# A change to a kernel

A Trainium2 kernel in raw Bass. Each change is traced through the code before it is run; then its result is given, and at the end why.

## The inputs

From the reference program:

~~~python
D_MODEL = 1024
BATCH = 1
SEQ = 512
DEPTH = 1
GRID_W = 64
CTX_LEN = 256
ATTN_HEADS = 4
ATTN_QK_DIM = 64
ATTN_V_DIM = 2 * ATTN_QK_DIM
ATTN_WIDTH = ATTN_HEADS * ATTN_V_DIM
QKV_WIDTH = 3 * ATTN_WIDTH
AXIS_DIM = ATTN_QK_DIM // 2
ROPE_THETA = 10000.0
Q_BLOCK = 128
POOL_WIDTH = D_MODEL - ATTN_WIDTH
POOL_WINDOWS = (2, 4, 8, 16)
N_POOL_GROUPS = len(POOL_WINDOWS)
POOL_GROUP = POOL_WIDTH // N_POOL_GROUPS
IN_WIDTH = QKV_WIDTH + POOL_WIDTH
N_EXPERTS = 64
TOP_K = 8
N_GROUPS = 8
TOPK_GROUPS = 4
EXPERT_DIM = 256
SHARED_DIM = 256
ROUTED_SCALE = 2.5
EXPERT_BLOCK = 256
EPS = 1e-6
kernel_name = "hybrid_diffattn_pool_moe_dit_layer"
_drawn_inputs = setup_inputs
def setup_inputs(seed: int = 0) -> dict:
    key = jax.random.key(seed)
    ks = jax.random.split(key, 32)
    f32 = jnp.float32
    L, D, E, F, FS = DEPTH, D_MODEL, N_EXPERTS, EXPERT_DIM, SHARED_DIM
    def nrm(k, shape, scale=1.0):
        return jax.random.normal(k, shape, f32) * scale
    def gain(k, shape, s=0.05):
        return 1.0 + s * jax.random.normal(k, shape, f32)
    return {
        "x": nrm(ks[0], (BATCH, SEQ, D)),
        "c": nrm(ks[1], (BATCH, D)),
        "ctx": nrm(ks[2], (BATCH, CTX_LEN, D)),
        "c_ctx": nrm(ks[3], (D,)),
        "w_ada": nrm(ks[4], (L, D, 6 * D), D ** -0.5),
        "b_ada": nrm(ks[5], (L, 6 * D), 0.01),
        "g_pre_mix": gain(ks[6], (L, D)),
        "g_post_mix": gain(ks[7], (L, D)),
        "g_pre_ffn": gain(ks[8], (L, D)),
        "g_post_ffn": gain(ks[9], (L, D)),
        "w_in": nrm(ks[10], (L, D, IN_WIDTH), D ** -0.5),
        "lambda_q1": nrm(ks[11], (L, ATTN_QK_DIM), 0.1),
        "lambda_k1": nrm(ks[12], (L, ATTN_QK_DIM), 0.1),
        "lambda_q2": nrm(ks[13], (L, ATTN_QK_DIM), 0.1),
        "lambda_k2": nrm(ks[14], (L, ATTN_QK_DIM), 0.1),
        "g_subln": gain(ks[15], (L, ATTN_V_DIM)),
        "w_pool": nrm(ks[16], (L, N_POOL_GROUPS, POOL_GROUP, POOL_GROUP), POOL_GROUP ** -0.5),
        "b_pool": nrm(ks[17], (L, POOL_WIDTH), 0.01),
        "pool_scale": gain(ks[18], (L, POOL_WIDTH), 0.1),
        "w_out": nrm(ks[19], (L, D, D), D ** -0.5),
        "w_router": nrm(ks[20], (L, D, E), D ** -0.5),
        "router_bias": nrm(ks[21], (L, E), 0.01),
        "w_e_gate": nrm(ks[22], (L, E, D, F), D ** -0.5),
        "w_e_up": nrm(ks[23], (L, E, D, F), D ** -0.5),
        "w_e_down": nrm(ks[24], (L, E, F, D), F ** -0.5),
        "w_sh_gate": nrm(ks[25], (L, D, FS), D ** -0.5),
        "w_sh_up": nrm(ks[26], (L, D, FS), D ** -0.5),
        "w_sh_down": nrm(ks[27], (L, FS, D), FS ** -0.5),
    }
def setup_inputs(seed=0):
    import zlib
    import numpy as np
    out = dict(_drawn_inputs(seed))
    spreads = {}
    factors = {}
    for name, (base, spread) in spreads.items():
        noise = np.random.default_rng([zlib.crc32(name.encode()), seed]).standard_normal(out[name].shape)
        drawn = base * np.exp(spread * noise) if base else spread * noise
        out[name] = __import__('jax').numpy.asarray(drawn.astype(out[name].dtype))
    for name, factor in factors.items():
        out[name] = (out[name] * factor).astype(out[name].dtype)
    return out
~~~

## The kernel

This version passes the check below. Parts that the changes do not touch are left out, as marked.

~~~python
from contextlib import ExitStack
import concourse.bass as bass
import numpy as np
from concourse import mybir
F32 = mybir.dt.float32
F32R = mybir.dt.float32r
I32 = mybir.dt.int32
U32 = mybir.dt.uint32
ALU = mybir.AluOpType
ACT = mybir.ActivationFunctionType
AX = mybir.AxisListType.X
P = 128
D = 1024
KD = D // P
T = 512
NT = T // P
CTX = 256
NC_ = CTX // P
KEYS = CTX + T
NKEY = KEYS // P
HEADS = 4
E = 64
TOPK = 8
F = 256
FJ = F // P
GRID_W = 64
EPS = 1e-6
LAM_INIT = 0.2
SCALE = 64 ** -0.5
ROUTED_SCALE = 2.5
WINDOWS = (2, 4, 8, 16)
FAR = 8192.0
NE = E + 1
SUB = 64
MAXB = 128
CW = KD * F
EW = 3 * CW
IOTA = 128
MAGIC = 12582912.0
PAD = 8
TP = T + 2 * PAD
NB = 6
C_ID = 0
C_EPS = C_ID + P
FIRST = C_EPS + 1
C_TRI = FIRST
C_ONE = C_TRI + P
C_IOTA = C_ONE + P
C_JLT = C_IOTA + IOTA
C_TOK = C_JLT + 64
C_U = C_TOK + NT
C_HALF = C_U + 1
C_LO = C_HALF + 1
C_FAC = C_LO + P
C_QUART = C_FAC + 64
NCONST = C_QUART + 1
# ... lines 57 to 86 left out
def build(nc, a, hbuf, sums, out):
    with ExitStack() as ctx:
        def sb(name, shape, dt=F32):
            return ctx.enter_context(nc.sbuf_tensor(name, shape, dt))
        def sem(name):
            return ctx.enter_context(nc.semaphore(name))
        xres = sb("xres", [P, NT, D])
        cst = sb("cst", [P, NCONST])
# ... lines 95 to 99 left out
        slot_idx = sb("slot_idx", [P, 136], I32)
        gidx = sb("gidx", [P, 2, 2], I32)
        sidx = sb("sidx", [P, 2], I32)
        slot_w = sb("slot_w", [P, 136])
# ... lines 104 to 107 left out
        with ExitStack() as first:
            def sb1(name, shape, dt=F32):
                return first.enter_context(nc.sbuf_tensor(name, shape, dt))
# ... lines 111 to 115 left out
        with ExitStack() as second:
            def sb2(name, shape, dt=F32):
                return second.enter_context(nc.sbuf_tensor(name, shape, dt))
# ... lines 119 to 121 left out
        with ExitStack() as third:
            def sb3(name, shape, dt=F32):
                return third.enter_context(nc.sbuf_tensor(name, shape, dt))
            acc = sb3("acc", [P, 2, NT, D])
            fscr = sb3("fscr", [P, D])
        psum = ctx.enter_context(nc.psum_tensor("psum", [P, 4096], F32))
        pp = [psum[:, 1024 * i:1024 * i + 1024] for i in range(4)]
# ... lines 129 to 145 left out
        pT = heads[:, 5120:7168].rearrange("p (g t) -> p g t", g=4)
        vv = heads[:, 7168:10240].rearrange("p (c n) -> p c n", c=NKEY)
        raw = rows[:, 0:1024].rearrange("p (b t) -> p b t", b=2)
        swp = rows[:, 1024:1536]
# ... lines 150 to 158 left out
        hTt = [r.rearrange("p (k t) -> p k t", k=KD)
               for r in (rope[:, 0:1024], heads[:, 7168:8192], heads[:, 8192:9216], heads[:, 9216:10240])]
        oall = ring[:, 22528:24576].rearrange("p (t h n) -> p t h n", t=NT, h=HEADS)
        poolT = actT[:, 0:2048].rearrange("p (g t) -> p g t", g=4)
        headT = actT[:, 2048:3072].rearrange("p (b h q) -> p b h q", b=2, h=HEADS)
        arow = rows[:, :].rearrange("p (r n) -> p r n", r=4)
        w_r = actT[:, 3072:3584].rearrange("p (k e) -> p k e", k=KD)
        kept = heads[:, 6144:7168]
        sct = kept[:, 0:256].rearrange("p (c e) -> p c e", c=NT)
        selt = kept[:, 256:512].rearrange("p (c e) -> p c e", c=NT)
        rt = heads[:, 0:1280].rearrange("p (s n) -> p s n", s=5)
        m8 = heads[:, 1280:1536]
        tnb = heads[:, 1536:1792]
        lsum = actT[:, 5952:5984].rearrange("p (u s) -> p u s", s=2)
        rl = actT[:, 5984:6016].rearrange("p (u s) -> p u s", s=2)
        ratio = actT[:, 6016:6032]
        nmx = actT[:, 6032:6036].rearrange("p (b s) -> p b s", b=2)
        mx = actT[:, 6104:6108].rearrange("p (b s) -> p b s", b=2)
        gsub8 = actT[:, 6038:6039]
        wk = kept[:, 864:896]
        e8 = kept[:, 896:928]
        posm = kept[:, 512:768].rearrange("p (c e) -> p c e", c=NT)
        p8 = kept[:, 768:800]
        sblk = kept[:, 800:832]
        nslo = kept[:, 832:864]
        pick = [heads[:, 3072 * i:3072 * i + 1024].rearrange("p (k q) -> p k q", k=TOPK) for i in range(2)]
        place2 = [heads[:, 3072 * i + 1024:3072 * i + 3072].rearrange("p (k v b) -> p k v b", k=TOPK, v=2)
                  for i in range(2)]
        weq = heads[:, 3072:5120].rearrange("p (c k e) -> p c k e", c=NT, k=TOPK)
        slot_g = cst[:, C_TRI:C_TRI + 2 * 136].bitcast(I32)
        vraw = rows[:, 1024:1024 + MAXB]
        xT = rows[:, 0:1024].rearrange("p (b k q) -> p b k q", b=2, k=KD)
        ysb = rows[:, 1024:2048].rearrange("p (b n) -> p b n", b=2)
        ysh = [hTt[i].rearrange("p k t -> p (k t)") for i in range(NT - 1)]
        ysh.append(cur_d[:].rearrange("p j n -> p (j n)"))
        sg_sh = rows[:, 2048:2304]
        hmid_sh = rows[:, 2304:2560]
        hT_sh = rows[:, 2560:3072].rearrange("p (b j q) -> p b j q", b=2, j=FJ)
        sg = rows[:, 2048:2176]
# ... lines 198 to 282 left out
        s_hrs = sem("h_rms")
        s_h = sem("h_ready")
        s_htp = sem("h_transposed")
        s_hte0 = sem("hT_evacuated")
        s_lg = sem("router_logits")
        s_lge = sem("router_exponentials")
        s_sel = sem("selection")
        s_e8 = sem("experts_in_order")
        s_wq = sem("scores_of_selected")
        s_wkr = sem("weights_summed")
        s_slo = sem("places_in_block")
        s_pick = sem("place_onehots")
        s_sh_st = [sem(f"shared_rows_stored{i}") for i in range(NT)]
        s_rk = sem("ranks")
        s_bt = sem("block_columns")
        s_btr = sem("block_rows")
        s_tab = sem("block_table")
        s_gi = sem("gather_indices_set")
        s_si = sem("scatter_indices_set")
        s_clr = sem("first_blocks_cleared")
        s_ab = sem("slot_onehots")
        s_tm = sem("slot_table_products")
        s_idx = sem("slot_table_kept")
        s_cgu = sem("gate_up_copied")
        s_cdn = sem("down_copied")
        s_gt = [sem(f"gathered{i}") for i in range(2)]
        s_xte = sem("block_transposed")
        s_raw = sem("slot_tokens_kept")
        s_sel2 = sem("slot_tokens_by_quarter")
        s_gu = sem("gate_up")
# ... lines 313 to 330 left out
        NSMALL = 8
        HALF_ROWS = (4, 6, 7, 9, 11, 12, 14, 16)
        UNITS = NT * HEADS
        OUT_POOL = [(j, n) for j in range(HEADS, KD) for n in range(2)]
        def kp(w, n):
            return w.rearrange("(p k) n -> p k n", k=n)
        @block.sync
        def _(sp):
# ... lines 339 to 381 left out
            def arrived(n):
                sp.wait_ge(s_wl[n % NB], 48 * (n // NB + 1))
                sp.sem_inc(s_w, 1)
# ... lines 385 to 411 left out
            for n in range(NB, NE):
# ... lines 413 to 415 left out
                else:
                    if n == NB + 1:
                        sp.wait_ge(s_tab, 1)
                    sp.wait_ge(s_dn, sp.value_load(ltab[0:1, n - NB - 1:n - NB], min_val=NT + 2, max_val=MAXB + NT + 1))
                load(n)
            for n in range(NE - 2, NE):
# ... lines 422 to 431 left out
        def _(pool):
            pool.wait_ge(s_ad2, 1)
            pool.dma_start(rope[:], a["rope"]).then_inc(s_rot, 16)
            pool.dma_start(cst[:, FIRST:], a["consts"][:, FIRST:]).then_inc(s_small, 16)
            with nc.allow_non_contiguous_dma(reason="three short vectors as columns"):
                pool.dma_start(gsub, a["g_subln"][0].rearrange("(p k) -> p k", k=1)).then_inc(s_small, 16)
# ... lines 438 to 453 left out
            def gather(b, q, set_by):
                pool.wait_ge(s_gi, set_by)
                pool.sem_inc(s_pgo, 1)
                for s in range(2):
                    pool.indirect_dma_start(xg[:, q, 256 * s:256 * s + 256], None, hrows,
                                            bass.IndirectOffsetOnAxis(gidx[:, q, s:s + 1].bitcast(U32), 0),
                                            bounds_check=4 * T - 1, oob_is_err=False).then_inc(s_gt[q], 16)
            def scatter(b, q, first=False):
                pool.wait_ge(s_si, 1 if first else b + 3)
                pool.sem_inc(s_pgo, 1)
                pool.indirect_dma_start(srows[q], bass.IndirectOffsetOnAxis(sidx[:, q:q + 1].bitcast(U32), 0),
                                        ysb[:, q, :], None, bounds_check=2 * T - 1, oob_is_err=False,
                                        compute_op=ALU.add).then_inc(s_scat[q], 16)
            pool.wait_ge(s_poolout, 4)
            pool.memset(xg[:], 0.0).then_inc(s_clr, 1)
            def score_of_selected(t):
                pool.wait_ge(s_e8, t + 1)
                pool.tensor_tensor(weq[:, t], weq[:, t], sct[:, t:t + 1, :].to_broadcast([P, TOPK, E]), ALU.mult)\
                    .then_inc(s_wq, 1)
# ... lines 473 to 504 left out
        def _(act):
            order = [0]
            def then(ins):
                order[0] += 1
                ins.then_inc(s_ca, 1)
                act.wait_ge(s_ca, order[0])
            act.dma_start(c2[:, 0, :], a["c"][0].rearrange("(p k) -> p k", k=KD)).then_inc(s_c, 16)
            act.dma_start(c2[:, 1, :], a["c_ctx"].rearrange("(p k) -> p k", k=KD)).then_inc(s_c, 16)
            act.dma_start(cst[:, 0:FIRST], a["consts"][:, 0:FIRST]).then_inc(s_cst, 16)
            act.dma_start(gcol, a["g_pre_mix"][0].rearrange("(p k) -> p k", k=KD)).then_inc(s_gb, 16)
            act.dma_start(bcol, a["b_ada"][0, 0:2 * D].rearrange("(r p k) -> p r k", r=2, k=KD)).then_inc(s_gb, 16)
# ... lines 516 to 524 left out
            act.wait_ge(s_cst, 16)
            act.activation(rstd, ssq, ACT.Sqrt, scale=1.0 / D, bias=cst[:, C_EPS:C_EPS + 1]).then_inc(s_sq, 1)
            def keep_turned(t):
                act.wait_ge(s_tp, t + 1)
                dst = hcT[:, :, t * P:(t + 1) * P] if t < NC_ else hxT[:, :, (t - NC_) * P:(t - NC_ + 1) * P]
                act.copy(dst, pp[t % 2][:, :].rearrange("p (k t) -> p k t", k=KD)).then_inc(s_tev, 1)
            for t in range(NC_ + NT):
                keep_turned(t)
            for n in range(22):
# ... lines 534 to 545 left out
                if n in HALF_ROWS:
                    k = HALF_ROWS.index(n)
                    act.wait_ge(s_wrow[1], 16 * (k + 1))
                    act.activation(wrow[1], wrow[1], ACT.Copy, scale=sc2[:, k, 0:1]).then_inc(s_pmul, 1)
            act.wait_ge(s_dots, 1)
            then(act.activation(dots, dots, ACT.Exp))
            act.sem_inc(s_sq, 1)
            def exponentials(u, s):
                if s == 0:
                    if u >= 3:
                        act.wait_ge(s_aTp, u - 2)
                    act.wait_ge(s_nmx, u + 1)
                c0 = 2 * KEYS * (u % 2) + KEYS * s
                act.activation(e12[u % 3][:, s, :], psum[:, c0:c0 + KEYS], ACT.Exp, bias=nmx[:, u % 2, s:s + 1],
                               scale=SCALE, accum_out=lsum[:, u, s:s + 1]).then_inc(s_exp, 1)
            def keep_probabilities(u):
                act.wait_ge(s_aTp, u + 1)
                if u >= 2:
                    act.wait_ge(s_o, u - 1)
                act.copy(aT[:, u % 2].rearrange("p (b c) q -> p b (c q)", b=2),
                         pp[3].rearrange("p (b n) -> p b n", b=2)[:, :, 0:KEYS // 2]).then_inc(s_aTe, 1)
            def keep_head_rows(u):
                t, h = divmod(u, HEADS)
                act.wait_ge(s_o, u + 1)
                act.activation(oall[:, t, h, :], pp[3][:, KEYS // 2:512], ACT.Copy, scale=rl[:, u, 0:1])\
                   .then_inc(s_oe, 1)
            def head_squares(u):
                t, h = divmod(u, HEADS)
                act.wait_ge(s_oe, u + 1)
                act.activation(junk[:, (u % 2) * P:(u % 2) * P + P], oall[:, t, h, :], ACT.Square,
                               accum_out=ossq[:, u:u + 1]).then_inc(s_osq, 1)
                if u:
                    act.wait_ge(s_osq, u)
# ... lines 579 to 588 left out
            act.wait_ge(s_osq, UNITS)
            act.activation(orst, ossq, ACT.Sqrt, scale=1.0 / P, bias=cst[:, C_EPS:C_EPS + 1]).then_inc(s_ors, 1)
            def keep_heads_turned(t):
                act.wait_ge(s_oT, t + 1)
                if t >= 2:
                    act.wait_ge(s_y, t - 1)
                act.activation(headT[:, t % 2], pp[2][:, 512 * (t % 2):512 * (t % 2) + 512]
                               .rearrange("p (h q) -> p h q", h=HEADS), ACT.Copy, scale=gsub8).then_inc(s_cat, 1)
            def y_rms(t):
                act.wait_ge(s_y, t + 1)
                then(act.activation(junk, pp[t % 2], ACT.Square, accum_out=yssq[:, t:t + 1]))
                act.activation(yrst[:, t:t + 1], yssq[:, t:t + 1], ACT.Sqrt, scale=1.0 / D,
                               bias=cst[:, C_EPS:C_EPS + 1]).then_inc(s_yrs, 1)
            def h_rms(t):
                act.wait_ge(s_x1, t + 1)
                then(act.activation(junk, xres[:, t, :], ACT.Square, accum_out=hssq[:, t:t + 1]))
                act.activation(hrst[:, t:t + 1], hssq[:, t:t + 1], ACT.Sqrt, scale=1.0 / D,
                               bias=cst[:, C_EPS:C_EPS + 1]).then_inc(s_hrs, 1)
            def keep_h_turned(t):
                act.wait_ge(s_htp, t + 1)
                act.copy(hTt[t], pp[3].rearrange("p (k t) -> p k t", k=KD)).then_inc(s_hte0, 1)
            def logit_exponentials(t):
                act.wait_ge(s_lg, t + 1)
                act.activation(rt[:, 0, t * E:(t + 1) * E], pp[3][:, 0:E], ACT.Exp, scale=-1.0).then_inc(s_lge, 1)
            def table_of(func):
                then(act.activation(vec[:, 188:189], cst[:, C_EPS:C_EPS + 1], func))
            def shared_silu(n):
                act.wait_ge(s_gu, n + 1)
                if n:
                    act.wait_ge(s_hm, n)
                act.activation(sg_sh, pp[2][:, 512 * (n % 2):512 * (n % 2) + F], ACT.Silu).then_inc(s_sil, 1)
            def shared_keep(n):
                act.wait_ge(s_ht, n + 1)
                if n >= 2:
                    act.wait_ge(s_dn, n - 1)
                act.copy(hT_sh[:, n % 2], pp[1][:, 512:512 + F].rearrange("p (j q) -> p j q", j=FJ)).then_inc(s_hte, 1)
            def shared_rows(n):
                act.wait_ge(s_dn, n + 1)
                if n == NT - 1:
                    act.wait_ge(s_sh_st[0], 16)
                act.copy(ysh[n], pp[3 if n == 2 else 0]).then_inc(s_yev, 1)
                act.wait_ge(s_yev, n + 1)
                act.dma_start(sums[0][n * P:(n + 1) * P, :], ysh[n]).then_inc(s_sh_st[n], 16)
            def pick_rows(c):
                if c == 0:
                    act.wait_ge(s_slo, 1)
                if c == 1:
                    act.wait_ge(s_wkr, 2)
                if c >= 2:
                    act.wait_ge(s_tm, c - 1)
                for k in range(TOPK):
                    last = act.activation(pick[c % 2][:, k, :], cst[:, C_LO:C_LO + P], ACT.Abs,
                                          bias=nslo[:, c * TOPK + k:c * TOPK + k + 1], scale=1.0)
                then(last)
                act.activation(pick[c % 2], pick[c % 2], ACT.Relu, bias=cst[:, C_ONE:C_ONE + 1], scale=-1.0)\
                   .then_inc(s_pick, 1)
            def copy_down(b):
                e = act.value_load(tab[0:1, bass.ds(b + 1, 1)], min_val=0, max_val=E - 1)
                act.wait_ge(s_w, e + 2)
                w0 = act.snap(((e + 1) % NB) * EW + 2 * CW)
                w = wring[:, bass.ds(w0, CW)].rearrange("p (j n) -> p j n", j=FJ)
                act.wait_ge(s_sh_st[NT - 1], 16)
                act.copy(cur_d[:], w[:, :, D // 2:]).then_inc(s_cdn, 1)
            def gather_index(b, q):
                act.wait_ge(s_xte, b - 1)
                act.copy(gidx[:, q, :], slot_g[:, bass.ds((b + 1) * 2, 2)]).then_inc(s_gi, 1)
            def scatter_index(b, q):
                act.copy(sidx[:, q:q + 1], slot_idx[:, bass.ds(b + 1, 1)]).then_inc(s_si, 1)
            keep_heads_turned(0)
            keep_heads_turned(1)
# ... lines 659 to 689 left out
            shared_keep(1)
            shared_rows(0)
            pick_rows(0)
            shared_rows(1)
            pick_rows(1)
            shared_keep(2)
            pick_rows(2)
            pick_rows(3)
            shared_silu(3)
            shared_rows(2)
            shared_keep(3)
            shared_rows(3)
            act.wait_ge(s_idx, 2)
            gather_index(2, 0)
            act.wait_ge(s_tab, 1)
            act.sem_inc(s_cdn, 1)
            nb = act.value_load(ntab[0:1, 0:1], min_val=E, max_val=MAXB - 1)
            def keep_y(n, q, scattered):
                act.wait_ge(s_dn, n)
                act.wait_ge(s_scat[q], scattered)
                act.copy(ysb[:, q, :], pp[0][:, 512 * q:512 * q + 512]).then_inc(s_yev, 1)
            with act.Fori(0, nb, 2) as i:
                for q in range(2):
                    act.wait_ge(s_gu, i + (q + NT + 1))
                    act.activation(sg, pp[2][:, 512 * q:512 * q + P], ACT.Silu).then_inc(s_sil, 1)
# ... lines 715 to 722 left out
            for t in range(NT):
                act.wait_ge(s_comb, t + 1)
                then(act.activation(fscr[:], acc[:, 0, t, :], ACT.Square, accum_out=fssq[:, t:t + 1]))
                act.activation(frst[:, t:t + 1], fssq[:, t:t + 1], ACT.Sqrt, scale=1.0 / D,
                               bias=cst[:, C_EPS:C_EPS + 1]).then_inc(s_frs, 1)
        @block.tensor
        def _(pe):
            pe.wait_ge(s_cst, 16)
            pe.wait_ge(s_silc, 1)
            def ada_rows(kk):
                pe.wait_ge(s_wa[kk], 16)
                if kk == 0:
                    pe.wait_ge(s_ad0, 1)
                cols = wa[kk // 2][:, kk % 2, :].rearrange("p (r q h k) -> p r h k q", r=2, h=2, k=4)
                for n in range(4):
                    last = pe.matmul(pp[2][32 * n:32 * n + 2, 0:512].rearrange("s (k q) -> s k q", k=4), sc2[:, kk, :],
                                     cols[:, n // 2, n % 2], start=(kk == 0), stop=(kk == KD - 1))
                return last
            def turn(t):
                pe.wait_ge(s_xn, t + 1)
                if t >= 2:
                    pe.wait_ge(s_tev, t - 1)
                for k in range(KD):
                    turned = pe.transpose(pp[t % 2][:, k * P:(k + 1) * P], xn[:, t % 4, k, :], ident)
                turned.then_inc(s_tp, 1)
# ... lines 748 to 779 left out
            def pool_products():
                pe.wait_ge(s_wpool, 16)
                for g in range(4):
                    pe.wait_ge(s_pd, g + 1)
                    pe.matmul(pp[2 + g // 2][:, 512 * (g % 2):512 * (g % 2) + 512], wpool[:, g, :], pT[:, g, :],
                              start=True, stop=True).then_inc(s_pm, 1)
            def modulation_rows():
                pe.wait_ge(s_small, 16 * NSMALL)
                pe.wait_ge(s_poolout, 4)
                for cc in range(8):
                    if cc % 4 == 0:
                        pe.wait_ge(s_part[cc // 4], KD)
                    if cc >= 2:
                        pe.wait_ge(s_adre, cc - 1)
                    pe.matmul(pp[3][:, 512 * (cc % 2):512 * (cc % 2) + 512], ones, part[:, 512 * cc:512 * cc + 512],
                              start=True, stop=True).then_inc(s_adr, 1)
            def scores(u):
                if u == 0:
# ... lines 798 to 813 left out
            def turn_probabilities(u):
                pe.wait_ge(s_a, u + 1)
                if u:
                    pe.wait_ge(s_aTe, u)
                else:
                    pe.wait_ge(s_adre, 8)
                for c in (3, 4, 5, 0, 1, 2):
                    if c == 0 and u:
                        pe.wait_ge(s_oe, u)
                    o0 = c // 3 * 512 + c % 3 * P
                    last = pe.transpose(pp[3][:, o0:o0 + P], e12[u % 3][:, 0, c * P:(c + 1) * P], ident)
                last.then_inc(s_aTp, 1)
            def attend(u):
                pe.wait_ge(s_aTe, u + 1)
                for c in range(NKEY):
                    last = pe.matmul(pp[3][:, KEYS // 2:512], aT[:, u % 2, c, :],
                                     vv[:, c, u % HEADS * P:(u % HEADS + 1) * P], start=(c == 0), stop=(c == NKEY - 1))
                last.then_inc(s_o, 1)
            def out_pool(t, terms):
                if t >= 2:
                    pe.wait_ge(s_yk, t - 1)
                for j, n in terms:
                    pe.matmul(pp[t % 2][:, 512 * n:512 * n + 512], poolT[:, j - HEADS, t * P:(t + 1) * P],
                              w_out[:, j, 512 * n:512 * n + 512], start=(j == HEADS), stop=False)
            def turn_heads(t):
                if t == 0:
                    pe.wait_ge(s_ors, 1)
                pe.wait_ge(s_on, t + 1)
                if t >= 2:
                    pe.wait_ge(s_cat, t - 1)
                for h in range(HEADS):
                    o0 = 512 * (t % 2) + h * P
                    last = pe.transpose(pp[2][:, o0:o0 + P], oall[:, t, h, :], ident)
                last.then_inc(s_oT, 1)
            def out_heads(t, js):
                pe.wait_ge(s_cat, t + 1)
                for j in js:
                    for n in range(2):
                        last = pe.matmul(pp[t % 2][:, 512 * n:512 * n + 512], headT[:, t % 2, j, :],
                                         w_out[:, j, 512 * n:512 * n + 512], start=False, stop=(j == HEADS - 1))
                if js[-1] == HEADS - 1:
                    last.then_inc(s_y, 1)
            def turn_h(t):
                pe.wait_ge(s_h, t + 1)
                if t:
                    pe.wait_ge(s_lge, t)
                else:
                    pe.wait_ge(s_oe, UNITS)
                for k in range(KD):
                    last = pe.transpose(pp[3][:, k * P:(k + 1) * P],
                                        y1[:, t % 2, k:D:KD], ident)
                last.then_inc(s_htp, 1)
            def logits(t):
                if t == 0:
                    pe.wait_ge(s_wr, 16)
                pe.wait_ge(s_hte0, t + 1)
                for k in range(KD):
                    last = pe.matmul(pp[3][:, 0:E], hTt[t][:, k, :], w_r[:, k, :], start=(k == 0), stop=(k == KD - 1))
                last.then_inc(s_lg, 1)
# ... lines 873 to 909 left out
            def ranks():
                pe.wait_ge(s_sel, NT)
                o = pp[3][:, 0:(NT + 1) * E].rearrange("p (c e) -> p c e", c=NT + 1)
                before = cst[:, C_TRI:C_TRI + P]
                def later(c):
                    return selt[:, c:c + 1, :].to_broadcast([P, NT - c, E])
                pe.matmul(o[:, 0, :], before, selt[:, 0, :], start=True, stop=True)
                pe.matmul(o[:, 1:, :], ones, later(0), start=True, stop=False)
                pe.matmul(o[:, 1:NT, :], before, selt[:, 1:, :], start=False, stop=False)
                for c in range(1, NT):
                    last = pe.matmul(o[:, c + 1:, :], ones, later(c), start=False, stop=(c == NT - 1))
                last.then_inc(s_rk, 1)
            def table_rows():
                pe.wait_ge(s_bt, 1)
                pe.matmul(pp[3][0:1, 512:512 + P], btab[:, 0:1], ident, start=True, stop=True).then_inc(s_btr, 1)
            def slot_table(c):
                pe.wait_ge(s_ab, c + 1)
                pe.wait_ge(s_pick, c + 1)
                for k in range(TOPK):
                    last = pe.matmul(pp[3][:, 0:2 * MAXB], pick[c % 2][:, k, :],
                                     place2[c % 2][:, k].rearrange("p v b -> p (v b)"),
                                     start=(c == 0 and k == 0), stop=(c == NT - 1 and k == TOPK - 1))
                last.then_inc(s_tm, 1)
            def quarters():
                pe.wait_ge(s_raw, 1)
                for s in range(2):
                    for c in range(4):
                        last = pe.matmul(pp[2][32 * c:32 * c + 32, MAXB * s:MAXB * s + MAXB],
                                         cst[:, C_ID + 32 * s:C_ID + 32 * s + 32], vraw, start=True, stop=True)
                last.then_inc(s_sel2, 1)
            def shared_gate_up(n, ks):
                if n == 0:
                    pe.wait_ge(s_w, 1)
                pe.wait_ge(s_hte0, n + 1)
                if n >= 2:
                    pe.wait_ge(s_hm, n - 1)
                o = pp[2][:, 512 * (n % 2):512 * (n % 2) + 512].rearrange("p (s f) -> p s f", s=2)
                w = wring[:, 0:2 * CW].rearrange("p (s k f) -> p s k f", s=2, k=KD)
                for k in ks:
                    last = pe.matmul(o, hTt[n][:, k, :], w[:, :, k, :], start=(k == 0), stop=(k == KD - 1))
                if ks[-1] == KD - 1:
                    last.then_inc(s_gu, 1)
            def shared_hidden(n):
                pe.wait_ge(s_hm, n + 1)
                if n:
                    pe.wait_ge(s_hte, n)
                for j in range(FJ):
                    last = pe.transpose(pp[1][:, 512 + j * P:512 + (j + 1) * P], hmid_sh[:, j * P:(j + 1) * P], ident)
                last.then_inc(s_ht, 1)
            def shared_down(n):
                pe.wait_ge(s_hte, n + 1)
                if n == 2:
                    pe.wait_ge(s_idx, 1)
                elif n:
                    pe.wait_ge(s_yev, min(n, 2))
                o = pp[3 if n == 2 else 0]
                w = wring[:, 2 * CW:3 * CW].rearrange("p (j n) -> p j n", j=FJ)
                for m in range(2):
                    for j in range(FJ):
                        last = pe.matmul(o[:, 512 * m:512 * m + 512], hT_sh[:, n % 2, j, :],
                                         w[:, j, 512 * m:512 * m + 512], start=(j == 0), stop=(j == FJ - 1))
                last.then_inc(s_dn, 1)
            def weights_of(b):
                e = pe.value_load(tab[0:1, bass.ds(b + 1, 1)], min_val=0, max_val=E - 1)
                return e, pe.snap(((e + 1) % NB) * EW)
            def gate_up(q, w0):
                w = wring[:, bass.ds(w0, 2 * CW)].rearrange("p (u k f) -> p u k f", u=2, k=KD)
                for k in range(KD):
                    for g in range(2):
                        last = pe.matmul(pp[2][SUB * g:SUB * g + SUB, 512 * q:512 * q + 2 * P]
                                         .rearrange("p (u f) -> p u f", u=2),
                                         xT[:, q, k, :], cur_g[:, q, :, k, :] if g else w[:, :, k, 0:P],
                                         start=(k == 0), stop=(k == KD - 1))
                last.then_inc(s_gu, 1)
            def down(q, w0):
                for j in range(FJ):
                    for g in range(2):
                        last = pe.matmul(pp[0][SUB * g:SUB * g + SUB, 512 * q:512 * q + 512],
                                         hTb[:, q, SUB * j:SUB * j + SUB],
                                         cur_d[:, j, :] if g else wring[:, bass.ds(w0 + (2 * CW + j * D), 512)],
                                         start=(j == 0), stop=(j == FJ - 1))
                last.then_inc(s_dn, 1)
            def turn_hidden(q):
                pe.transpose(pp[3][:, 512 * q:512 * q + P], hmid, ident).then_inc(s_ht, 1)
# ... lines 994 to 1046 left out
        def _(dve):
            order = [0]
            def then(ins):
                order[0] += 1
                ins.then_inc(s_cd, 1)
                dve.wait_ge(s_cd, order[0])
# ... lines 1053 to 1082 left out
            def add_half_row(k):
                if k == 0:
                    dve.wait_ge(s_brow, 16)
                else:
                    dve.wait_ge(s_part[0], k)
                dve.wait_ge(s_wrow[0], 16 * (k + 1))
                dve.scalar_tensor_tensor(part[:, 0:2048], wrow[0], sc2[:, k, 0:1], part[:, 0:2048],
                                         ALU.mult, ALU.add).then_inc(s_part[0], 1)
# ... lines 1091 to 1151 left out
            def route(t):
# ... lines 1153 to 1175 left out
                def spread(v):
                    return v.rearrange("p (g a) -> p g a", a=1).to_broadcast([P, 8, 8])
# ... lines 1178 to 1187 left out
                dve.tensor_tensor(weq[:, t], msk[:, t:t + 1, :].to_broadcast([P, TOPK, E]),
                                  e8[:, t * TOPK:(t + 1) * TOPK].rearrange("p (k a) -> p k a", a=1)
                                  .to_broadcast([P, TOPK, E]), ALU.is_equal).then_inc(s_e8, 1)
            def score_maxima(u):
                c0 = 2 * KEYS * (u % 2)
                dve.wait_ge(s_sc, u + 1)
                if u >= 2:
                    dve.wait_ge(s_nmx, u - 1)
                then(dve.tensor_reduce(mx[:, u % 2], psum[:, c0:c0 + 2 * KEYS].rearrange("p (s n) -> p s n", s=2), AX, ALU.max))
                dve.tensor_scalar(nmx[:, u % 2], mx[:, u % 2], -SCALE, None, ALU.mult).then_inc(s_nmx, 1)
            def difference(u):
                e = e12[u % 3]
                dve.wait_ge(s_exp, 2 * u + 2)
                then(dve.reciprocal(rl[:, u], lsum[:, u]))
                then(dve.tensor_scalar(ratio[:, u:u + 1], lsum[:, u, 0:1], rl[:, u, 1:2], lam, ALU.mult, ALU.mult))
                dve.scalar_tensor_tensor(e[:, 0, :], e[:, 1, :], ratio[:, u:u + 1], e[:, 0, :],
                                         ALU.mult, ALU.add).then_inc(s_a, 1)
            def normalise_heads(t):
                dve.tensor_tensor(oall[:, t], oall[:, t],
                                  orst[:, t * HEADS:(t + 1) * HEADS].rearrange("p (h a) -> p h a", a=1)
                                  .to_broadcast([P, HEADS, P]), ALU.mult).then_inc(s_on, 1)
            def mix_into_x(t):
                y = y1[:, t % 2, :]
                dve.wait_ge(s_yrs, t + 1)
                if t >= 2:
                    dve.wait_ge(s_hst[t % 2], 16 * (t // 2))
                    dve.wait_ge(s_htp, t - 1)
                then(dve.reciprocal(yrst[:, t:t + 1], yrst[:, t:t + 1]))
                then(dve.scalar_tensor_tensor(y, pp[t % 2], yrst[:, t:t + 1], arow[:, 0], ALU.mult, ALU.mult))
                dve.sem_inc(s_yk, 1)
                dve.tensor_tensor(xres[:, t, :], xres[:, t, :], y, ALU.add).then_inc(s_x1, 1)
            def expert_input(t):
                dve.wait_ge(s_hrs, t + 1)
                then(dve.reciprocal(hrst[:, t:t + 1], hrst[:, t:t + 1]))
                h = y1[:, t % 2, :]
                then(dve.scalar_tensor_tensor(h, xres[:, t, :], hrst[:, t:t + 1], arow[:, 2], ALU.mult, ALU.mult))
                dve.tensor_tensor(h, h, arow[:, 1], ALU.add).then_inc(s_h, 1)
# ... lines 1225 to 1236 left out
            then(dve.memset(slot_w[:], 2 * FAR))
            dve.tensor_copy(sidx[:], slot_w[:, 0:2]).then_inc(s_si, 1)
            then(dve.tensor_copy(slot_idx[:], slot_w[:]))
            dve.memset(slot_w[:], 0.0)
# ... lines 1241 to 1244 left out
            def shared_mid(n):
                dve.wait_ge(s_sil, n + 1)
                if n:
                    dve.wait_ge(s_ht, n)
                dve.tensor_tensor(hmid_sh, sg_sh, pp[2][:, 512 * (n % 2) + F:512 * (n % 2) + 2 * F], ALU.mult)\
                   .then_inc(s_hm, 1)
# ... lines 1251 to 1264 left out
            def weights_of_selected(t0, t1):
                dve.wait_ge(s_wq, t1)
                dve.tensor_reduce(wk[:, t0 * TOPK:t1 * TOPK], weq[:, t0:t1].rearrange("p c k e -> p (c k) e"), AX,
                                  ALU.add).then_inc(s_wkr, 1)
# ... lines 1269 to 1277 left out
            then(dve.scalar_tensor_tensor(posm, own.rearrange("p (a e) -> p a e", a=1).to_broadcast([P, NT, E]),
                                          float(SUB), pp[3][:, 0:NT * E].rearrange("p (c e) -> p c e", c=NT),
                                          ALU.mult, ALU.add))
            then(dve.scalar_tensor_tensor(posm, posm, 1.0, selt, ALU.add, ALU.mult))
            for c in range(NT):
                last = dve.max(p8[:, c * TOPK:(c + 1) * TOPK], posm[:, c, :])
            then(last)
            then(dve.tensor_scalar(sblk, p8, -(SUB / 2 + 0.5), 1.0 / SUB, ALU.add, ALU.mult))
            then(dve.tensor_scalar(sblk, sblk, MAGIC, None, ALU.add))
            then(dve.tensor_scalar(sblk, sblk, MAGIC, None, ALU.subtract))
            dve.scalar_tensor_tensor(nslo, sblk, float(SUB), p8, ALU.mult, ALU.subtract).then_inc(s_slo, 1)
            weights_of_selected(NT - 1, NT)
            then(dve.tensor_reduce(btab[:, 0:1], done, AX, ALU.add))
            dve.tensor_scalar(btab[:, 0:1], btab[:, 0:1], float(E - 1), None, ALU.min).then_inc(s_bt, 1)
            dve.wait_ge(s_wkr, 2)
            then(dve.tensor_reduce(rsum, wk.rearrange("p (c k) -> p c k", c=NT), AX, ALU.add))
            then(dve.reciprocal(rsum, rsum))
            w4 = wk.rearrange("p (c k) -> p c k", c=NT)
            then(dve.scalar_tensor_tensor(w4, w4, ROUTED_SCALE, rsum.rearrange("p (c a) -> p c a", a=1)
                                          .to_broadcast([P, NT, TOPK]), ALU.mult, ALU.mult))
            def block_table():
                then(dve.tensor_scalar(ltab[0:1, :], cum[0:1, :], float(NT + 1), None, ALU.add))
                then(dve.tensor_copy(ntab[0:1, 0:1], cum[0:1, E - 1:E]))
                dve.wait_ge(s_btr, 1)
                dve.tensor_scalar(tab[0:1, 0:1], ones[0:1, 0:1], 0.0, None, ALU.mult)
                then(dve.tensor_scalar(tab[0:1, P + 1:P + 16], ones[0:1, 0:15], float(E - 1), None, ALU.mult))
                then(dve.tensor_copy(tab[0:1, 1:P + 1], pp[3][0:1, 512:512 + P]))
                dve.sem_inc(s_tab, 1)
            def onehots(c):
                if c >= 2:
                    dve.wait_ge(s_tm, c - 1)
                def col(v, n):
                    return v[:, c * TOPK:(c + 1) * TOPK].rearrange("p (k a) -> p k a", a=1).to_broadcast([P, TOPK, n])
                def row(c0, n):
                    return cst[:, c0:c0 + n].rearrange("p (a n) -> p a n", a=1).to_broadcast([P, TOPK, n])
                b = place2[c % 2]
                then(dve.tensor_tensor(b[:, :, 1, :], row(C_IOTA, MAXB), col(sblk, MAXB), ALU.is_equal))
                then(dve.tensor_scalar(b[:, :, 0, :], b[:, :, 1, :], cst[:, C_TOK + c:C_TOK + c + 1], None, ALU.mult))
                dve.tensor_tensor(b[:, :, 1, :], b[:, :, 1, :], col(wk, MAXB), ALU.mult).then_inc(s_ab, 1)
            onehots(0)
            shared_mid(2)
            onehots(1)
            block_table()
            onehots(2)
            onehots(3)
            dve.wait_ge(s_tm, NT)
            dve.tensor_copy(vraw, pp[3][:, 0:MAXB]).then_inc(s_raw, 1)
            dve.tensor_scalar(slot_idx[:, 1:1 + MAXB], pp[3][:, 0:MAXB], cst[:, C_HALF:C_HALF + 1], None, ALU.add)
            then(dve.tensor_copy(slot_w[:, 0:MAXB], pp[3][:, MAXB:2 * MAXB]))
            dve.sem_inc(s_idx, 1)
            dve.wait_ge(s_sel2, 1)
            tok = pp[2][:, 0:2 * MAXB].rearrange("p (s b) -> p b s", s=2)
            dve.tensor_scalar(gidx[:], tok[:, 0:2, :], 2.0, cst[:, C_QUART:C_QUART + 1], ALU.mult, ALU.add)\
               .then_inc(s_gi, 1)
            dve.tensor_scalar(slot_g[:, 2 + 2 * MAXB:2 * 136], ident[:, 0:14], 0.0, 4 * FAR, ALU.mult, ALU.add)
            then(dve.tensor_scalar(slot_g[:, 2:2 + 2 * MAXB].rearrange("p (b s) -> p b s", s=2), tok, 2.0,
                                   cst[:, C_QUART:C_QUART + 1], ALU.mult, ALU.add))
            dve.sem_inc(s_idx, 1)
            def copy_gate_up(b, q):
                e = dve.value_load(tab[0:1, bass.ds(b + 1, 1)], min_val=0, max_val=E - 1)
                dve.wait_ge(s_w, e + 2)
                w0 = dve.snap(((e + 1) % NB) * EW)
                w = wring[:, bass.ds(w0, 2 * CW)].rearrange("p (u k f) -> p u k f", u=2, k=KD)
                dve.wait_ge(s_sh_st[1 + q], 16)
                dve.tensor_copy(cur_g[:, q], w[:, :, :, P:]).then_inc(s_cgu, 1)
            def turn_block(q, gathered):
                dve.wait_ge(s_gt[q], gathered)
                dve.transpose(xT[:, q].rearrange("p k (s r) -> p s k r", s=2),
                              xg[:, q, :].rearrange("p (s r k) -> p s k r", s=2, k=KD)).then_inc(s_xte, 1)
# ... lines 1347 to 1349 left out
            turn_block(0, 32)
            nb = dve.value_load(ntab[0:1, 0:1], min_val=E, max_val=MAXB - 1)
            with dve.Fori(0, nb, 2) as i:
                for q in range(2):
# ... lines 1354 to 1356 left out
                    dve.wait_ge(s_sil, i + (q + NT + 1))
                    dve.scalar_tensor_tensor(hmid, sg, slot_w[:, bass.ds(i + q, 1)],
                                             pp[2][:, 512 * q + P:512 * q + 2 * P], ALU.mult, ALU.mult)\
                       .then_inc(s_hm, 1)
                    dve.wait_ge(s_ht, i + (q + NT + 2))
                    dve.tensor_copy(hTb[:, q, :], pp[3][:, 512 * q:512 * q + P]).then_inc(s_hte, 1)
            def add_sums(t):
                dve.wait_ge(s_yin[t], 32)
                dve.tensor_tensor(acc[:, 0, t, :], acc[:, 0, t, :], acc[:, 1, t, :], ALU.add).then_inc(s_comb, 1)
            def finish(t):
                y = acc[:, 0, t, :]
                dve.wait_ge(s_frs, t + 1)
                then(dve.reciprocal(frst[:, t:t + 1], frst[:, t:t + 1]))
                then(dve.scalar_tensor_tensor(y, y, frst[:, t:t + 1], arow[:, 3], ALU.mult, ALU.mult))
                dve.tensor_tensor(y, y, xres[:, t, :], ALU.add).then_inc(s_fin, 1)
# ... lines 1372 to 1376 left out
_INS = ["x", "c", "ctx", "c_ctx", "w_ada", "b_ada", "g_pre_mix", "g_post_mix", "g_pre_ffn", "g_post_ffn", "w_in",
        "lambda_q1", "lambda_k1", "lambda_q2", "lambda_k2", "g_subln", "w_pool", "b_pool", "pool_scale", "w_out",
        "w_router", "router_bias", "w_e_gate", "w_e_up", "w_e_down", "w_sh_gate", "w_sh_up", "w_sh_down"]
def kernel(**inputs):
# ... lines 1381 to 1384 left out
    for name in _INS:
        arr = np.ascontiguousarray(inputs[name])
        arrays[f"in_{name}"] = arr
        aps[name] = nc.dram_tensor(f"in_{name}", arr.shape, mybir.dt.from_np(arr.dtype), kind="ExternalInput").ap()
    arrays["in_consts"], arrays["in_rope"] = constants()
    aps["rope"] = nc.dram_tensor("in_rope", (P, 2 * T), F32, kind="ExternalInput").ap()
    aps["consts"] = nc.dram_tensor("in_consts", (P, NCONST), F32, kind="ExternalInput").ap()
    out = nc.dram_tensor("out_y", (1, T, D), F32, kind="ExternalOutput").ap()
    hbuf = nc.dram_tensor("h_rows", (T, D), F32, kind="Internal").ap()
    sums = [nc.dram_tensor(f"expert_sums{i}", (T, D), F32, kind="Internal").ap() for i in range(2)]
# ... lines 1395 to 1398 left out
~~~

## The check

Each version is built for the chip and then run in the instruction-level simulator with its race detector on. The run must end, and the outputs must be finite and agree with the reference within bounds. A version can fail by a data race, a semaphore race, a deadlock, NaN or inf, wrong values, a read of memory that it has not written, or a refusal by the build. The simulator fills memory that was never written with NaN and refuses most reads of bytes that still belong to an earlier tile.

## Change 1, to the kernel above

~~~diff
--- before.py
+++ after.py
@@ -181,8 +181,8 @@
         p8 = kept[:, 768:800]
         sblk = kept[:, 800:832]
         nslo = kept[:, 832:864]
-        pick = [heads[:, 3072 * i:3072 * i + 1024].rearrange("p (k q) -> p k q", k=TOPK) for i in range(2)]
-        place2 = [heads[:, 3072 * i + 1024:3072 * i + 3072].rearrange("p (k v b) -> p k v b", k=TOPK, v=2)
+        pick = [heads[:, 3072 * i:3072 * i + 1024].rearrange("p (v k r) -> p v k r", v=2, k=TOPK) for i in range(2)]
+        place2 = [heads[:, 3072 * i + 1024:3072 * i + 3072].rearrange("p (v k b) -> p v k b", v=2, k=TOPK)
                   for i in range(2)]
         weq = heads[:, 3072:5120].rearrange("p (c k e) -> p c k e", c=NT, k=TOPK)
         slot_g = cst[:, C_TRI:C_TRI + 2 * 136].bitcast(I32)
@@ -292,6 +292,7 @@
         s_wkr = sem("weights_summed")
         s_slo = sem("places_in_block")
         s_pick = sem("place_onehots")
+        s_tpick = sem("place_onehots_by_token")
         s_sh_st = [sem(f"shared_rows_stored{i}") for i in range(NT)]
         s_rk = sem("ranks")
         s_bt = sem("block_columns")
@@ -637,10 +638,10 @@
                 if c >= 2:
                     act.wait_ge(s_tm, c - 1)
                 for k in range(TOPK):
-                    last = act.activation(pick[c % 2][:, k, :], cst[:, C_LO:C_LO + P], ACT.Abs,
+                    last = act.activation(pick[c % 2][:, 0, k, :], cst[:, C_LO:C_LO + SUB], ACT.Abs,
                                           bias=nslo[:, c * TOPK + k:c * TOPK + k + 1], scale=1.0)
                 then(last)
-                act.activation(pick[c % 2], pick[c % 2], ACT.Relu, bias=cst[:, C_ONE:C_ONE + 1], scale=-1.0)\
+                act.activation(pick[c % 2][:, 0], pick[c % 2][:, 0], ACT.Relu, bias=cst[:, C_ONE:C_ONE + 1], scale=-1.0)\
                    .then_inc(s_pick, 1)
             def copy_down(b):
                 e = act.value_load(tab[0:1, bass.ds(b + 1, 1)], min_val=0, max_val=E - 1)
@@ -699,7 +700,7 @@
             shared_rows(2)
             shared_keep(3)
             shared_rows(3)
-            act.wait_ge(s_idx, 2)
+            act.wait_ge(s_idx, 1)
             gather_index(2, 0)
             act.wait_ge(s_tab, 1)
             act.sem_inc(s_cdn, 1)
@@ -925,13 +926,19 @@
             def slot_table(c):
                 pe.wait_ge(s_ab, c + 1)
                 pe.wait_ge(s_pick, c + 1)
+                pe.wait_ge(s_tpick, c + 1)
                 for k in range(TOPK):
-                    last = pe.matmul(pp[3][:, 0:2 * MAXB], pick[c % 2][:, k, :],
-                                     place2[c % 2][:, k].rearrange("p v b -> p (v b)"),
-                                     start=(c == 0 and k == 0), stop=(c == NT - 1 and k == TOPK - 1))
+                    for g in range(2):
+                        last = pe.matmul(pp[3][SUB * g:SUB * g + SUB, 0:MAXB], pick[c % 2][:, 1 - g, k, :],
+                                         place2[c % 2][:, g, k, :], start=(c == 0 and k == 0),
+                                         stop=(c == NT - 1 and k == TOPK - 1))
                 last.then_inc(s_tm, 1)
             def quarters():
                 pe.wait_ge(s_raw, 1)
+                for v in range(2):
+                    for g in range(2):
+                        pe.matmul(pp[2][SUB * g:SUB * g + SUB, MAXB * (2 + v):MAXB * (3 + v)],
+                                  cst[:, C_ID + SUB * v:C_ID + SUB * v + SUB], vraw, start=True, stop=True)
                 for s in range(2):
                     for c in range(4):
                         last = pe.matmul(pp[2][32 * c:32 * c + 32, MAXB * s:MAXB * s + MAXB],
@@ -959,7 +966,7 @@
             def shared_down(n):
                 pe.wait_ge(s_hte, n + 1)
                 if n == 2:
-                    pe.wait_ge(s_idx, 1)
+                    pe.wait_ge(s_raw, 1)
                 elif n:
                     pe.wait_ge(s_yev, min(n, 2))
                 o = pp[3 if n == 2 else 0]
@@ -1311,24 +1318,31 @@
                 def row(c0, n):
                     return cst[:, c0:c0 + n].rearrange("p (a n) -> p a n", a=1).to_broadcast([P, TOPK, n])
                 b = place2[c % 2]
-                then(dve.tensor_tensor(b[:, :, 1, :], row(C_IOTA, MAXB), col(sblk, MAXB), ALU.is_equal))
-                then(dve.tensor_scalar(b[:, :, 0, :], b[:, :, 1, :], cst[:, C_TOK + c:C_TOK + c + 1], None, ALU.mult))
-                dve.tensor_tensor(b[:, :, 1, :], b[:, :, 1, :], col(wk, MAXB), ALU.mult).then_inc(s_ab, 1)
+                then(dve.tensor_tensor(b[:, 0], row(C_IOTA, MAXB), col(sblk, MAXB), ALU.is_equal))
+                dve.tensor_tensor(b[:, 1], b[:, 0], col(wk, MAXB), ALU.mult).then_inc(s_ab, 1)
+            def scaled_picks(c):
+                dve.wait_ge(s_pick, c + 1)
+                dve.tensor_scalar(pick[c % 2][:, 1], pick[c % 2][:, 0], cst[:, C_TOK + c:C_TOK + c + 1], None, ALU.mult)\
+                   .then_inc(s_tpick, 1)
             onehots(0)
+            scaled_picks(0)
             shared_mid(2)
             onehots(1)
+            scaled_picks(1)
             block_table()
             onehots(2)
+            scaled_picks(2)
             onehots(3)
+            scaled_picks(3)
             dve.wait_ge(s_tm, NT)
             dve.tensor_copy(vraw, pp[3][:, 0:MAXB]).then_inc(s_raw, 1)
-            dve.tensor_scalar(slot_idx[:, 1:1 + MAXB], pp[3][:, 0:MAXB], cst[:, C_HALF:C_HALF + 1], None, ALU.add)
-            then(dve.tensor_copy(slot_w[:, 0:MAXB], pp[3][:, MAXB:2 * MAXB]))
-            dve.sem_inc(s_idx, 1)
             dve.wait_ge(s_sel2, 1)
             tok = pp[2][:, 0:2 * MAXB].rearrange("p (s b) -> p b s", s=2)
             dve.tensor_scalar(gidx[:], tok[:, 0:2, :], 2.0, cst[:, C_QUART:C_QUART + 1], ALU.mult, ALU.add)\
                .then_inc(s_gi, 1)
+            dve.tensor_scalar(slot_idx[:, 1:1 + MAXB], pp[2][:, 2 * MAXB:3 * MAXB], cst[:, C_HALF:C_HALF + 1], None,
+                              ALU.add)
+            dve.tensor_copy(slot_w[:, 0:MAXB], pp[2][:, 3 * MAXB:4 * MAXB])
             dve.tensor_scalar(slot_g[:, 2 + 2 * MAXB:2 * 136], ident[:, 0:14], 0.0, 4 * FAR, ALU.mult, ALU.add)
             then(dve.tensor_scalar(slot_g[:, 2:2 + 2 * MAXB].rearrange("p (b s) -> p b s", s=2), tok, 2.0,
                                    cst[:, C_QUART:C_QUART + 1], ALU.mult, ALU.add))
~~~

### Trace

1. Hunks in order.
 - Views: `pick[i]` becomes [P, v=2, k=8, r=64] over the same 1024 columns. `place2[i]` becomes [P, v=2, k=8, b=128] over the same 2048.
 - New semaphore `s_tpick`.
 - `pick_rows`: Abs and Relu write only `[:, 0]`, from 64 columns of C_LO.
 - ACT waits `s_idx` 1 where it waited 2.
 - `slot_table`: waits `s_tpick`; two 64-row products into `pp[3][.., 0:128]` (bank 6).
 - `quarters`: four more matmuls into `pp[2]` columns 256:512 (bank 4).
 - `shared_down(2)` waits `s_raw` 1 where it waited `s_idx` 1.
 - DVE: `onehots` in two instructions, new `scaled_picks`, `slot_idx` and `slot_w` now read from `pp[2]` after `s_sel2`, first `s_idx` increment removed.

2. Arithmetic. Before, each product gave rows q=0..127 and columns (token, weight). Now g=0 uses `pick[:, 1]` (one-hot times C_TOK) with `place2[:, 0]` (block equality), so tokens go to rows 0..63. g=1 uses `pick[:, 0]` with `place2[:, 1]` (equality times `wk`), so weights go to rows 64..127. The token factor moved from one operand to the other; each product and the sum over picks are the same.
 Do 64 columns of C_LO suffice? `nslo = 64*sblk - p8`, with p8 - 64*sblk in 1..64: p8=1 rounds -0.49 to 0, p8=64 rounds +0.49 to 0, p8=65 rounds 0.508 to 1. The constants are not printed, but the old `quarters` took all its slot tokens from rows 0..63 (identity columns 0:32 and 32:64), so the first 64 columns must name all 64 slots. Rows 64..127 served the second half of the same block, through C_HALF, so they must have repeated the first.

3. Expansion in `quarters`. v=0 has stationary C_ID columns 0:64, which selects `vraw` rows 0..63 (tokens) into rows 0:64 for g=0 and 64:128 for g=1, at columns 256:384. v=1 selects rows 64..127 (weights) into 384:512. The old s products still select rows 0..31 and 32..63, both token rows. The reads `pp[2][:, 256:384]` and `[:, 384:512]` match and all 128 partitions are written. Weights now pass through an fp32 identity product; the other terms are zero times finite values. Values stay finite and equal, and C_HALF is still added afterwards.

4. PSUM bits. In `slot_table`, g=0 and g=1 both have start at c=0, k=0. Does the second clear the first? The Trainium skill's PSUM page makes the zero region the bank times the 32-partition quadrants written. Rows 0..63 are quadrants 0,1 and rows 64..127 are quadrants 2,3, so the groups stay independent. In `quarters` each matmul is a single start/stop write; later starts clear bits, not data, and nothing accumulates there. Columns end at 512, inside bank 4. M=64 at output partition 64 is a form `gate_up` also uses.

5. `pick` hazards. `scaled_picks(c)` waits `s_pick >= c+1`, after the Relu, then writes `pick[c%2][:, 1]`. For c=2, did PE finish reading slot 0? `pick_rows(2)` waits `s_tm` 1, and `onehots(2)` on the same DVE waits `s_tm` 1. For c=3 both wait 2. PE waits `s_tpick` c+1 before reading. For c=1, columns 3584:4096 overlap `weq`; its readers finished by DVE's own `s_wkr` 2 wait. For c=0 the rest of `heads` 0:1024 was behind `s_slo` and then `s_pick` 1.

6. `place2`. `b[:, 0]` completes under `then`, `b[:, 1]` carries `s_ab`. PE's wait on `s_ab` c+1 covers both. Shapes are [P,8,128] throughout, and each matmul gets [128,64] and [128,128].

7. Deadlock by the added DVE waits? `scaled_picks(0)` needs `pick_rows(0)`, which follows `shared_rows(0)` (`s_dn` 1). That would cycle only if PE put `shared_hidden(2)` (`s_hm` 3) ahead of `shared_down(0)`; PE's call order is left out, and such an order is not the natural one. `scaled_picks(1)` needs `pick_rows(1)` after `shared_rows(1)`: `s_dn` 2, with `shared_mid(2)` already issued on DVE. Then `pick_rows(2)` needs `shared_keep(2)`: `s_ht` 3, from `s_hm` 3, already given, and `s_tm` 1 from `slot_table(0)`, whose `s_tpick` 1 is set. `pick_rows(3)` needs `s_tm` 2; `slot_table(1)` has `s_ab` 2 and `s_tpick` 2. No use of `shared_silu(3)` precedes it. `block_table` waits `s_btr`: its producer needs only `s_bt`, given earlier, and cannot stand behind `slot_table(2)`, which needed `onehots(2)` even before.

8. `shared_down(2)` overwrites banks 6 and 7. The only late read of bank 6 is now the `vraw` copy carrying `s_raw`; the two other reads moved to bank 4. The `block_table` read of bank 7 is under `then` before it. Closed by `pe.wait_ge(s_raw, 1)`.

9. Bank 4. Were earlier readers done before `quarters` writes 256:512? `shared_mid(2)` reads 256:512; `shared_hidden(2)` waits `s_hm` 3 and must precede `slot_table(2)` through `shared_keep(2)` and `pick_rows(2)`. It also waited `s_sil` 3. After `quarters`, does expert `gate_up` of q=0 overwrite bank 4 during the new reads? The `slot_idx` and `slot_w` reads precede `then(slot_g...)`, whose completion DVE waits before `turn_block(0, 32)` produces `xT`. ScalarE and VectorE queues are strict FIFO by the skill's PSUM page; that page does not itself give completion order for the two unmarked reads, though the old `slot_idx` write had the same form ahead of a marked one. `shared_gate_up(3)` uses bank 5.

10. `s_idx`: the one remaining increment follows `slot_g` under `then`, and printed waits ask 1. `slot_idx` and `slot_w` are issued ahead of it, so ACT's `gather_index(2, 0)` and later scatter indices come after. A left-out wait for 2 would hang, but none is shown. `slot_w` as a scalar in the loop is read after the same `then`.

11. Legality. Each DVE instruction has at most one PSUM input; `slot_idx` is an SBUF int32 output as before. `slot_g` overwrites C_TRI and onward for 272 columns, ending inside C_IOTA, below C_TOK and C_LO; `onehots` and picks are complete by `s_tm` 4.

12. Weighing. No fault follows from the printed lines. The riskiest new access is the DVE read of `pp[2]` 256:512 against the expert `gate_up`; the closing line is `then(dve.tensor_scalar(slot_g[...], tok, ...))` before `turn_block`. The residual risk is the unprinted PE order against `scaled_picks(0)` and `scaled_picks(1)`. The forecast is a pass.

Verdict before the run: it passes the check (chance of passing: 86 in 100).

### Result

The version passed the check. It also gave the right result on a Trainium2 chip.

## Why change 1 passed

A near version failed with a semaphore race:

~~~text
SemaphoreRace: Activation (I-1639) increments semaphore 191:place_onehots from 2 to 3 and is not ordered after PE (I-2792)'s wait for it >= 2, which can be met by DVE (I-3952) (incremented it to 2) and also by this update: on hardware the wait may pass after either.
~~~

From that version to this one:

~~~diff
--- before.py
+++ after.py
@@ -293,4 +293,5 @@
         s_slo = sem("places_in_block")
         s_pick = sem("place_onehots")
+        s_tpick = sem("place_onehots_by_token")
         s_sh_st = [sem(f"shared_rows_stored{i}") for i in range(NT)]
         s_rk = sem("ranks")
@@ -925,5 +926,6 @@
             def slot_table(c):
                 pe.wait_ge(s_ab, c + 1)
-                pe.wait_ge(s_pick, 2 * c + 2)
+                pe.wait_ge(s_pick, c + 1)
+                pe.wait_ge(s_tpick, c + 1)
                 for k in range(TOPK):
                     for g in range(2):
@@ -1320,7 +1322,7 @@
                 dve.tensor_tensor(b[:, 1], b[:, 0], col(wk, MAXB), ALU.mult).then_inc(s_ab, 1)
             def scaled_picks(c):
-                dve.wait_ge(s_pick, 2 * c + 1)
+                dve.wait_ge(s_pick, c + 1)
                 dve.tensor_scalar(pick[c % 2][:, 1], pick[c % 2][:, 0], cst[:, C_TOK + c:C_TOK + c + 1], None, ALU.mult)\
-                   .then_inc(s_pick, 1)
+                   .then_inc(s_tpick, 1)
             onehots(0)
             scaled_picks(0)
~~~

The place that could most easily break is the handover of `pick[c % 2]` to PE, because two engines now write it: ACT writes half 0 and DVE writes half 1. Each half has its own counter. `pick_rows` raises only `s_pick`, `scaled_picks` raises only `s_tpick`, and `slot_table` waits `c + 1` on both. The line that keeps it right is `pe.wait_ge(s_tpick, c + 1)`, since only DVE's product can meet it.

In the near version `scaled_picks` raised `s_pick` too, and PE waited `2 * c + 2`. For c=0 that is 2, meant as ACT's Relu plus DVE's product. Nothing printed holds `pick_rows(1)` behind `scaled_picks(0)` or `slot_table(0)`: its own wait is `s_wkr` 2, and waits on `s_tm` begin at c=2. ACT's two Relus could therefore make 2 while `pick[0][:, 1]` was unscaled.

The message shows this: the Activation update from 2 to 3, `pick_rows(1)`'s Relu, is not ordered after PE's wait for 2, which DVE's increment met in that run. The deciding rule comes from the message: a wait must not be one that a different increment, ordered neither after the wait nor after the increments it counted, can also meet. Harm from the near version on a chip was not run.

The trace in hindsight. Step 5 came nearest to deciding it: it pairs the writers of `pick` with their waits and names PE's wait for `s_tpick`. It never lists the incrementers of `s_pick` and `s_tpick`, so the near version's risk is left without a stated reason. Steps 8 and 9 do close the moved PSUM reads, by `pe.wait_ge(s_raw, 1)` and by the `then` on `slot_g` before `turn_block`. Step 7 rested on PE's left-out call order, and step 10 on there being no left-out wait for `s_idx` 2. The completed run settles both against a deadlock. Step 2's claim that the first 64 columns of C_LO name all 64 slots was inferred without the printed constants; the correct values bear it out.

To carry over. When a change makes a second engine produce part of what a consumer waits for, list every increment of each semaphore and ask whether the first engine's next-round increment can fill the count. Here ACT could run one round ahead, so each producer was given its own semaphore.
